# A change to a kernel

A Trainium2 kernel in raw Bass. Each change is traced through the code before it is run; then its result is given, and at the end why.

## The inputs

From the reference program:

~~~python
D_MODEL = 1024
BATCH = 1
SEQ = 256
DEPTH = 1
D_MIX = D_MODEL
ATTN_HEADS = 8
HEAD_DIM = 64
D_ATTN = ATTN_HEADS * HEAD_DIM
CONV_GROUPS = 8
D_CONV = D_MIX - D_ATTN
CONV_WIDTH = 3
IDX_HEADS = 8
IDX_DIM = 64
MAX_TOPK = 256
Q_BLOCK = 128
PEER_HEADS = 8
PEER_KEYS = 128
PEER_EXPERTS = PEER_KEYS * PEER_KEYS
PEER_HALF = 128
PEER_QDIM = 2 * PEER_HALF
PEER_TOPK = 16
EPS = 1e-6
SPLITS = [D_ATTN, D_ATTN, D_ATTN, D_CONV, D_CONV, D_CONV, IDX_HEADS * IDX_DIM, IDX_DIM, IDX_HEADS]
D_IN = sum(SPLITS)
DEPTH_2 = 2
N_Q_HEADS = 8
N_KV_HEADS = 2
ATTN_WIDTH = N_Q_HEADS * HEAD_DIM
KV_WIDTH = N_KV_HEADS * HEAD_DIM
WINDOW = 128
ATTN_BLOCK = 128
GMLP_GROUPS = 4
GMLP_GROUP_DIM = 128
GMLP_WIDTH = GMLP_GROUPS * GMLP_GROUP_DIM
CHUNK = 128
SPLITS_2 = (ATTN_WIDTH, KV_WIDTH, KV_WIDTH, ATTN_WIDTH,
          GMLP_WIDTH, GMLP_WIDTH, GMLP_WIDTH, D_MODEL, D_MODEL)
IN_WIDTH = sum(SPLITS_2)
ALPHA = (2 * DEPTH_2) ** 0.25
BETA = (8 * DEPTH_2) ** -0.25
LN_EPS = 1e-5
def setup_inputs(seed=0):
    out = dict(first_inputs(seed))
    for name, value in second_inputs(seed + 1).items():
        if name != "x":
            out[name + "_2"] = value
    return out
def setup_inputs(seed=0):
    import zlib
    import numpy as np
    out = dict(_drawn_inputs(seed))
    spreads = {}
    factors = {'norm2_w': 3.552,
     'q_norm_w': 8.0,
     'k_norm_w': 8.0,
     'conv_b': 8.0,
     'attn_out_norm_w': 4.049,
     'conv_out_norm_w': 4.512,
     'b_in_2': 8.0,
     'attn_sinks_2': 58.396,
     'gmlp_ln_g_2': 64.0,
     'gmlp_ln_b_2': 64.0,
     'b_spatial_2': 29.177,
     'b_out_2': 3.041}
    for name, (base, spread) in spreads.items():
        noise = np.random.default_rng([zlib.crc32(name.encode()), seed]).standard_normal(out[name].shape)
        drawn = base * np.exp(spread * noise) if base else spread * noise
        out[name] = __import__('jax').numpy.asarray(drawn.astype(out[name].dtype))
    for name, factor in factors.items():
        out[name] = (out[name] * factor).astype(out[name].dtype)
    return out
~~~

## The kernel

This version passes the check below. Parts that the changes do not touch are left out, as marked.

~~~python
from collections import namedtuple
from contextlib import ExitStack
import concourse.bass as bass
from concourse import mybir
ALU = mybir.AluOpType
ACT = mybir.ActivationFunctionType
AX = mybir.AxisListType.X
F32 = mybir.dt.float32
F32R = mybir.dt.float32r
I32 = mybir.dt.int32
U32 = mybir.dt.uint32
P = 128
T = 256
NT = T // P
D = 1024
KC = D // P
# ... lines 17 to 21 left out
EXPERT_HEADS, KEYS, PICKS = 8, 128, 16
# ... lines 23 to 27 left out
RING = 4
# ... lines 29 to 34 left out
SLOTS, LOW_SLOTS = 12, 6
PAIRS = SLOTS - LOW_SLOTS
AHEAD = 2
EXPERTS = 4
N1W, N2W, B_ADA, CONV_W, CONV_B, ATT_W, CNV_W, Q_W, K_W, COLS = 0, 8, 16, 64, 76, 80, 84, 88, 89, 90
# ... lines 40 to 43 left out
UNITS_1 = halves("iq") + [("idx", 0, 136, KC)]
# ... lines 45 to 48 left out
def queries_of(h):
    return ("wq", h * 2 * KEYS, 2 * KEYS, KC)
# ... lines 51 to 109 left out
def uses_of_layer():
    out, piece = [], 0
    def columns(name, n, owner="a"):
# ... lines 113 to 136 left out
USES, PIECES = uses_of_layer()
# ... lines 138 to 165 left out
        at += size
    return out
LAST_PICK = NT * EXPERT_HEADS * PICKS - 1
# ... lines 169 to 174 stand in the diff
    GROUPS_BEFORE.append(GROUPS_BEFORE[-1] + len(groups_of(g)))
BY_ROWS = (0, 4, 1, 5, 2, 6, 3, 7)
WIDE_BANKS = (0, 2, 1, 3)
# ... lines 178 to 184 left out
class Chain:
    def __init__(self, eng, sem):
        self.eng, self.sem, self.n = eng, sem, 0
    def mark(self, ins):
        self.n += 1
        ins.then_inc(self.sem, 1)
    def wait(self, back=0):
        self.eng.wait_ge(self.sem, self.n - back)
    def link(self, ins):
        self.mark(ins)
        self.wait()
def build(nc, a, out):
    ctx = ExitStack()
    with ctx:
        def sb(name, shape, dt=F32):
            return ctx.enter_context(nc.sbuf_tensor(name, shape, dt))
        def sem(name):
            return ctx.enter_context(nc.semaphore(name))
# ... lines 203 to 206 left out
        low_pairs = sb("low_pairs", [P, LOW_PLACES, 2 * D])
# ... lines 208 to 212 left out
        xT = sb("xT", [P, KC, T])
        hT = sb("hT", [P, KC, T])
        work = sb("work", [P, 8192])
        wsT = sb("wsT", [P, LAYERS * 4, P])
        pq = sb("pq", [P, 2, 2, T])
        sink = sb("sink", [P, LAYERS, HEADS])
        cols = sb("cols", [P, COLS])
        lcol = sb("lcol", [P, LAYERS, LCOLS])
        mod = sb("mod", [P, 48])
        gain = sb("gain", [P, KC])
        scale_bias = sb("scale_bias", [P, KC])
        eps = sb("eps", [P, 2])
        ident = sb("ident", [P, P])
        ones = sb("ones", [P, P])
# ... lines 227 to 232 stand in the diff
        warm = sb("warm", [P, 1])
        qk_root_, inv_q, inv_k = sb("qk_root_", [P, 2, NT * HEADS]), sb("inv_q", [P, NT, HEADS]), sb("inv_k", [P, NT * HEADS])
        inv_k_T, qk_weight = sb("inv_k_T", [P, P]), sb("qk_weight", [P, 1])
        ystat = sb("ystat", [P, NT, 2])
        top8 = sb("top8", [P, NT, 8])
        bn = sb("bn", [P, NT, 6])
        mv = sb("mv", [P, NT, 2])
# ... lines 240 to 256 left out
        sq = y_place.take(KC * T).rearrange("p (c t) -> p c t", t=T)
# ... lines 258 to 277 left out
        s_all = w2.take(NT * EXPERT_HEADS * 2 * KEYS).rearrange("p (g k) -> p g k", k=2 * KEYS)
# ... lines 279 to 285 left out
        top = w3.take(PICKS)
# ... lines 287 to 291 left out
        negtop = w3.take(1)
        gate = [w3.take(PICKS) for _ in range(EXPERTS)]
        gate_sum = [w3.take(1) for _ in range(EXPERTS)]
# ... lines 295 to 299 left out
        count16 = sb("count16", [P, PICKS], I32)
        last_ada = low_pairs[:, 2, :].rearrange("p (s d) -> p s d", d=D)
        FIRST_HEADS_AT = ADA_RING * D
        own_place = {OWN_UNIT: own_unit, HELD_QUERY: low_pairs[:, 7, :]} | {n: low_pairs[:, 6, 512 * i:512 * i + 512] for i, n in enumerate(SUB_UNITS)} | \
# ... lines 304 to 312 stand in the diff
        kT = r4.take(T)
        vT = r4.take(T)
# ... lines 315 to 342 left out
        aux = ctx.enter_context(nc.psum_tensor("aux", [P, 6, 512], F32))
# ... lines 344 to 349 left out
        ada_used = sem("ada_used")
# ... lines 351 to 355 left out
        sums = sem("sums")
        mod_ready = sem("mod_ready")
        std_ready = sem("std_ready")
        h_ready, h_rounded = sem("h_ready"), sem("h_rounded")
        h_scaled = sem("h_scaled")
# ... lines 361 to 373 left out
        taken_act, taken_dve = sem("taken_act"), sem("taken_dve")
# ... lines 375 to 380 left out
            return k if l is None else l * per + k
        names = ("logits", "negmax", "probs", "p_turned", "p_out", "summed", "y_done")
# ... lines 383 to 388 stand in the diff
        h2_turned = sem("h2_turned")
        routed, gate_exp, dotted, dots_act, weighted, diag_ready = (
            sem("routed"), sem("gate_exp"), sem("dotted"), sem("dots_act"), sem("weighted"), sem("diag_ready"))
        pair_loaded = [sem(f"pair_loaded{s}") for s in range(SLOTS)]
        pair_used = sem("pair_used")
# ... lines 394 to 432 left out
        def bank_free(pe, m):
            b, j, first, _ = SEATS_1[m]
# ... lines 435 to 438 left out
        def w_wait(eng, n):
            if n in OWN_UNITS:
                eng.wait_ge(own_loaded[own_group(n)], 16 * len(OWN_GROUPS[own_group(n)]))
            else:
                eng.wait_ge(w_loaded[raw_turn(n) % RING], 16 * (raw_turn(n) // RING + 1))
        def w_slot(n):
            width, chunks = UNITS_1[n][2:] if n < N1 else (256, KC)
            z = own_place[n] if n in OWN_UNITS else wring[:, raw_turn(n) % RING, :]
            return z[:, 0:chunks * width].rearrange("p (k n) -> p k n", n=width)
# ... lines 448 to 495 left out
        def layer_raw(l, p):
            slot = wring[:, raw_turn(N1 + l * N2 + p // 2) % RING, :]
# ... lines 498 to 545 left out
        def _(sp):
            for z, done_ in zip((slice(0, HC), slice(HC, KC)), x_loaded):
                sp.dma_start(xT[:, z, :], a["xT"][:, z, :]).then_inc(done_, 16)
            def load_ada(n):
                place, turn, was = ada_place(n)
                if was is not None:
                    sp.wait_ge(ada_used, was + 1)
                sp.dma_start(ada[:, place, :], a["w_ada"][ada_column(n)]).then_inc(ada_loaded[place], 16)
            def load_unit(n):
                src = a["w1"][:, AT_1[n]:AT_1[n + 1]]
                if n in OWN_UNITS:
                    sp.dma_start(own_place[n], src).then_inc(own_loaded[own_group(n)], 16)
                else:
                    s = raw_turn(n) % RING
                    sp.dma_start(wring[:, s, 0:AT_1[n + 1] - AT_1[n]], src).then_inc(w_loaded[s], 16)
# ... lines 561 to 564 left out
            for n in LOAD_ORDER:
                if n == FIRST_HEADS[0]:
                    sp.wait_ge(att1["p_turned"], 6)
                if n == FIRST_HEADS[1]:
                    sp.wait_ge(att1["summed"], 1)
                if n == FIRST_HEADS[2]:
                    sp.wait_ge(att1["summed"], NT)
                if n == LOAD_ORDER[-1]:
                    sp.wait_ge(proj, M1)
                    sp.dma_start(last_ada, a["w_ada"][RING_TILES:].rearrange("n p d -> p n d")).then_inc(last_ada_loaded, 16)
                    load_unit(HELD_QUERY)
                    sp.wait_ge(sums, 1 + NT)
                    for own in SUB_UNITS:
                        load_unit(own)
                if raw_turn(n) >= RING and n not in OWN_UNITS:
                    was = raw_unit(raw_turn(n) - RING)
                    if was < BATCH:
                        sp.wait_ge(proj, 2 * was + 2)
                    elif was < MIX_UNITS:
                        split_wait(sp, last_piece(was, PIECES_1))
                    else:
                        sp.wait_ge(queries, UNITS_1[was][1] // P + 2)
# ... lines 587 to 589 left out
            sp.wait_ge(queries, 2 * EXPERT_HEADS)
            sp.wait_ge(expert_scores, EXPERT_HEADS)
            def load_rows(dst, name, l, done):
                sp.dma_start(dst, a[name][l:l + 1].partition_broadcast(P).rearrange("p o d -> p (o d)")).then_inc(done, 16)
            for l in range(LAYERS):
# ... lines 595 to 604 stand in the diff
                        load_rows(late_rows, "late_rows", 0, late_rows_loaded)
                    if l == 0 and n == 6:
                        load_rows(brow.rearrange("p l n -> p (l n)"), "brow", 0, brow_loaded)
                    if n == 10:
                        if l == 0:
                            sp.wait_ge(x0_turned, 2 * NT)
                        else:
                            wait_emptied(sp, l - 1, use("gg", 3))
                        load_rows(gate_rows, "gate_rows", l, gate_rows_loaded)
                    if n == 17:
                        sp.wait_ge(att2["summed"], l * NT + NT)
                        load_rows(norm_rows, "norm_rows", l, norm_rows_loaded)
                        if l + 1 < LAYERS:
                            sp.wait_ge(x0_taken, 2 * NT)
                            sp.wait_ge(vn_ready, l * NT + NT)
                            load_rows(late_rows, "late_rows", l + 1, late_rows_loaded)
                    if unit - RING >= N1:
                        was, q = divmod(unit - RING - N1, N2)
                        wait_lo(sp, was, 2 * q)
                        wait_lo(sp, was, 2 * q + 1)
                    s = raw_turn(unit) % RING
                    sp.dma_start(wring[:, s, :], a["w2"][l, n]).then_inc(w_loaded[s], 16)
            for t in range(NT):
                for c in range(2):
                    sp.wait_ge(x_normed, (LAYERS - 1) * 2 * NT + 2 * t + c + 1)
                    sp.dma_start(out[tile_of(t), half(c)], res[:, t, half(c)]).then_inc(stored, 16)
            sp.wait_ge(stored, 16 * 2 * NT)
        @block.gpsimd
        def _(pool):
            chain = Chain(pool, pool_chain)
            pool.memset(eps[:, 0:1], RMS_EPS).then_inc(const_ready, 1)
            pool.memset(eps[:, 1:2], LN_EPS).then_inc(const_ready, 1)
            pool.memset(ones[:, :], 1.0).then_inc(const_ready, 1)
            pool.memset(mean[:, :], 1.0 / D).then_inc(const_ready, 1)
# ... lines 639 to 661 left out
                pool.wait_ge(taken_act, base + 4 + c + 1)
                pool.tensor_tensor(u[:, c, 2:], u[:, c, 2:], cc[:, c, :], ALU.mult).then_inc(u_ready, 1)
            for g in range(NT * EXPERT_HEADS):
# ... lines 665 to 682 stand in the diff
                                          base=P, pattern=[[0, HEADS], [-1, T]], channel_multiplier=1))
            pool.affine_select(out=bias8[:, :, :], in_=bias8[:, :, :], compare_op=ALU.is_ge, fill=MASKED,
                               base=-1, pattern=[[0, HEADS], [1, T]], channel_multiplier=-1).then_inc(bias_ready, 1)
            for l in range(1, LAYERS):
                pool.wait_ge(late_rows_loaded, 16 * (l + 1))
                pool.wait_ge(x_normed, l * 2 * NT)
                for t in range(NT):
                    pool.wait_ge(x_turned, (l - 1) * 2 * NT + 2 * t + 2)
                    chain.link(pool.tensor_scalar(res[:, t, :], res[:, t, :], ALPHA, None, ALU.mult))
                    pool.tensor_tensor(res[:, t, :], res[:, t, :], out_row, ALU.add).then_inc(residual, 1)
        @block.scalar
        def _(act):
            chain = Chain(act, act_chain)
            act.dma_start(cbc[0:1, :], a["c"]).then_inc(c_loaded, 16)
            act.dma_start(cols[:, :], a["cols"]).then_inc(cols_loaded, 16)
# ... lines 698 to 703 left out
            nc.scalar.activation(scale_bias[:, :], cols[:, B_ADA + KC:B_ADA + 2 * KC], ACT.Identity, bias=ones[:, 0:1]).then_inc(mod_ready, 1)
            act.wait_ge(mod_ready, 1)
            act.wait_ge(sums, 1)
            nc.scalar.activation(rstd[:, :], aux[:, 0, 0:T], ACT.Sqrt, bias=eps[:, 0:1], scale=1.0 / D).then_inc(std_ready, 1)
# ... lines 708 to 712 left out
            for c in range(KC):
                act.wait_ge(ada_used, 2 * c + 2)
                nc.scalar.activation(gain[:, c:c + 1], mod[:, KC + c:KC + c + 1], ACT.Identity, bias=scale_bias[:, c:c + 1]).then_inc(mod_ready, 1)
                nc.scalar.activation(mod[:, c:c + 1], mod[:, c:c + 1], ACT.Identity, bias=cols[:, B_ADA + c:B_ADA + c + 1]).then_inc(mod_ready, 1)
                act.wait_ge(h_scaled, c + 1)
# ... lines 718 to 767 left out
            def exps(s, buf, t, l=None, scale=None, heads=range(HEADS)):
                act.wait_ge(s["negmax"], at(l, NT, t + 1))
                for h in heads:
                    nc.scalar.activation(probs(buf, t, h), probs(buf, t, h), ACT.Exp, bias=smax[:, t, h:h + 1],
                                         scale=scale[:, t, h:h + 1] if scale is not None else 1.0, accum_out=ssum[:, t, h:h + 1]).then_inc(s["probs"], 1)
# ... lines 773 to 792 left out
            for c in range(HC):
                act.wait_ge(conv_y, c + 1)
                nc.scalar.activation(sq[:, c, :], cc[:, c, :], ACT.Square).then_inc(conv_sq, 1)
            nc.scalar.activation(warm[:, :], eps[:, 0:1], ACT.Sqrt)
            p_out(att1, pt_buf, 1)
            def y_root(t):
                act.wait_ge(att1["y_out"], t + 1)
                nc.scalar.activation(qn[:, 2 * t:2 * t + 2, :].rearrange("p c t -> p (c t)"), ytok[:, t, :], ACT.Square, accum_out=ystat[:, t, 0:1]).then_inc(att1["y_sq"], 1)
                act.wait_ge(att1["y_sq"], t + 1)
                nc.scalar.activation(ystat[:, t, 1:2], ystat[:, t, 0:1], ACT.Sqrt, bias=eps[:, 0:1], scale=1.0 / 512) \
                    .then_inc(att1["y_std"], 1)
            def y_hi_part(t):
                ts = slice(t * P, (t + 1) * P)
                act.wait_ge(att1["y_turned"], t + 1)
                for c in range(HC):
                    nc.scalar.activation(yaT[:, c, ts], aux[:, 2 + t, c * P:(c + 1) * P], ACT.Copy,
                                         scale=cols[:, ATT_W + c:ATT_W + c + 1]).then_inc(att1["y_done"], 1)
                act.wait_ge(att1["y_done"], (t + 1) * HC)
                nc.scalar.copy(xh[:, 0:HC, ts], yaT[:, :, ts]).then_inc(mix_hi, 1)
            act.wait_ge(conv_sum, 1)
            nc.scalar.activation(rstd[:, :], conv_sums, ACT.Sqrt, bias=eps[:, 0:1], scale=1.0 / 512).then_inc(conv_std, 1)
            y_root(0)
            round_to(27)
            for c in range(HC):
                act.wait_ge(conv_done, c + 1)
                nc.scalar.copy(xh[:, HC + c, :], cc[:, c, :]).then_inc(mix_hi, 1)
            round_to(28)
            y_root(1)
            y_hi_part(0)
# ... lines 822 to 846 stand in the diff
                        act.wait_ge(expert_scores, h - 1)
# ... lines 848 to 871 stand in the diff
                    nc.scalar.copy(quarter(xh, t, c), quarter(xT, t, c)).then_inc(xh_ready, 1)
            for g in range(NT * EXPERT_HEADS):
                for k, (first, size) in enumerate(groups_of(g)):
                    some = slice(first, first + size)
                    act.wait_ge(dotted, g * PICKS + first + size)
                    nc.scalar.activation(act_dots[g % 2][:, some], dots[g % 2][:, some], ACT.Gelu_apprx_tanh).then_inc(dots_act, 1)
                    act.wait_ge(weighted, GROUPS_BEFORE[g] + k + 1)
                    for j in range(first, first + size):
                        if g:
                            act.wait_ge(pair_used, (g - 1) * PICKS + j + 1)
                        nc.scalar.activation(diag[:, j, :], ident[:, :], ACT.Copy, scale=weight[g % 2][:, j:j + 1]).then_inc(diag_ready, 1)
# ... lines 883 to 887 left out
                    if g == LAST_GROUP and first == 8:
                        act.wait_ge(pair_used, WHI_PICKS)
# ... lines 890 to 892 left out
                    if g == LAST_GROUP and first == 12:
                        act.wait_ge(pair_used, XH_PICKS)
# ... lines 895 to 899 left out
            for l in range(LAYERS):
                def col(n):
                    return lcol[:, l, n:n + 1]
                def take_pair(u, dst, func, bias):
                    wait_filled(act, l, u)
                    nc.scalar.activation(dst[0], bank(u)[:, 0:T], func, bias=col(bias[0]))
                    nc.scalar.activation(dst[1], bank(u)[:, T:], func, bias=col(bias[1])).then_inc(emptied["a"], 1)
# ... lines 907 to 990 left out
        def _(pe):
            mm = nc.tensor.matmul
            chunk = [0]
            piece = [0]
            def next_pieces(n):
                first = piece[0]
# ... lines 997 to 1038 left out
            def keep_busy(n, b):
                pe.wait_ge(const_ready, 13)
                for _ in range(n):
                    mm(aux[:, b, 0:2 * P], ident[:, :], wsT[:, 0:2, :].rearrange("p g t -> p (g t)"), start=True, stop=True)
# ... lines 1043 to 1161 left out
            turn_p(att1, p_buf)
            def v_of_head(h, k):
                return v1[:, k, head1(h) * DH:(head1(h) + 1) * DH]
            sum_v(att1, pt_buf, v_of_head, tiles=(0, ))
            bank_free(pe, M1 - KC + 2)
            for c in range(HC):
                pe.wait_ge(conv_sq, c + 1)
# ... lines 1169 to 1174 stand in the diff
            chunk[0], piece[0] = out_0 + HELD, first_piece + HELD
            def held_out(n, k):
                hi, lo = parts(first_piece + n)
# ... lines 1178 to 1185 left out
            turn_y(att1, ytok, tiles=(1, ))
# ... lines 1187 to 1189 left out
                for k in range(HC, KC):
                    held_out(n, k)
            for n in range(HELD):
# ... lines 1193 to 1201 stand in the diff
                            ins.then_inc(sums, 1)
# ... lines 1203 to 1210 stand in the diff
                ins.then_inc(h2_turned, 1)
            def score_query(h):
# ... lines 1213 to 1219 stand in the diff
                    for k in range(KC):
                        ins = mm(aux[:, 4 + s, ts], w[:, k, s * P:(s + 1) * P], hT[:, k, ts], start=(k == 0), stop=(k == KC - 1))
                    ins.then_inc(queries, 1)
            def score_keys(h):
                n = UNITS_1.index(keys_of(h - h % 2))
                w_wait(pe, n)
                w = w_slot(n)
# ... lines 1227 to 1233 stand in the diff
                ins.then_inc(expert_scores, 1)
            def sum_pair(t, n):
                pe.wait_ge(diag_ready, n + 1)
                for c in range(KC):
# ... lines 1238 to 1257 stand in the diff
                    pe.wait_ge(x_split, l * 2 * NT + 2 * t + c + 1)
                return xh, xl, ready
            def rows_pass(l, u, hi, lo, ready, at_=None, last_piece_behind=None):
                ts, last = tile_of(USES[u].tile), 2 * len(USES[u].pieces) - 1
                for i, p in enumerate(USES[u].pieces):
# ... lines 1263 to 1270 left out
                    for j in range(2):
                        k = 2 * i + j
                        if k % 4 == 0:
                            ready(k // 4)
                        mm(bank(u), hi[:, k, ts], w_hi_[:, j, :], start=(k == 0), stop=False)
# ... lines 1276 to 1288 stand in the diff
                score_keys(h)
            for g in range(NT * EXPERT_HEADS):
                if g == EXPERT_HEADS - AHEAD - 1:
                    pe.wait_ge(scores_out, EXPERT_HEADS)
                    turn_h2(1)
                for k, (first, size) in enumerate(groups_of(g)):
                    for j in range(first, first + size):
# ... lines 1296 to 1394 left out
        def _(dve):
            v = nc.vector
            chain = Chain(dve, dve_chain)
            def ada_dots(lo, hi):
                for n in range(lo, hi):
# ... lines 1400 to 1402 left out
                    v.tensor_tensor_reduce(tile, tile, cbc, 1.0, 0.0, ALU.mult, ALU.add,
                                           mod[:, ada_column(n):ada_column(n) + 1]).then_inc(ada_used, 1)
            def ada_bias(lo, hi):
                dve.wait_ge(ada_used, hi)
                chain.link(v.tensor_tensor(mod[:, lo:hi], mod[:, lo:hi], cols[:, B_ADA + lo:B_ADA + hi], ALU.add))
            def last_ada_tiles():
                dve.wait_ge(last_ada_loaded, 16)
                for c in range(LAST_TILES):
                    tile = last_ada[:, c, :]
                    v.tensor_tensor_reduce(tile, tile, cbc, 1.0, 0.0, ALU.mult, ALU.add,
                                           mod[:, RING_TILES + c:RING_TILES + c + 1]).then_inc(last_ada_used, 1)
                dve.wait_ge(ada_used, RING_TILES)
                dve.wait_ge(last_ada_used, LAST_TILES)
                chain.link(v.tensor_tensor(mod[:, LAST_ADA:], mod[:, LAST_ADA:], cols[:, B_ADA + LAST_ADA:B_ADA + 6 * KC], ALU.add))
            def part(n):
# ... lines 1418 to 1431 stand in the diff
            dve.wait_ge(c_silu, 2)
            lowered = [0]
# ... lines 1434 to 1437 left out
            def h_low(c):
                dve.wait_ge(h_rounded, c + 1)
                v.tensor_tensor(xl[:, c, :], hT[:, c, :], full(xh[:, c, :]), ALU.subtract).then_inc(h_split, 1)
            dve.wait_ge(const_ready, 3)
            def scale_h(lo, hi):
                for c in range(lo, hi):
                    v.scalar_tensor_tensor(hT[:, c, :], xT[:, c, :], cols[:, N1W + c:N1W + c + 1], rstd[:, :], ALU.mult, ALU.mult).then_inc(h_scaled, 1)
            ada_dots(0, 3)
            dve.wait_ge(std_ready, 1)
# ... lines 1447 to 1488 left out
            for t in range(NT):
                chain.wait(back=1)
                chain.mark(v.tensor_tensor(keep[t], score[t], left[t], ALU.is_gt))
            for t in range(NT):
                chain.wait(back=1 - t)
# ... lines 1494 to 1501 left out
            v.reciprocal(inv_k[:, :], qk_root_[:, 1, :]).then_inc(qk_inv, 1)
            chain.wait()
# ... lines 1504 to 1509 left out
            chain.wait()
# ... lines 1511 to 1514 left out
            def mask_logits(s, buf, bias, t, l=None, scale=ATT_SCALE):
                for h in heads_of(t):
                    dve.wait_ge(s["logits"], at(l, 6, banks_done(t, h)))
                    chain.mark(v.tensor_tensor_reduce(probs(buf, t, h), logit_bank(t, h), bias(t, h), scale, LOW,
                                                      ALU.add, ALU.max, smax[:, t, h:h + 1]))
                chain.wait()
# ... lines 1521 to 1526 stand in the diff
                v.scalar_tensor_tensor(smax[:, t, :], smax[:, t, :], -1.0, inv_q[:, t, :], ALU.mult, ALU.mult).then_inc(att1["negmax"], 1)
                if t:
                    ada_dots(34, 36)
                low_to(22 + 2 * t)
            def over_sums(s, y, t, l=None):
                chain.link(v.reciprocal(ssum[:, t, :], ssum[:, t, :]))
# ... lines 1533 to 1540 left out
            for tap in (1, 0):
                for c in range(HC):
                    chain.wait(back=HC - 1)
# ... lines 1544 to 1546 left out
            for c in range(HC):
                dve.wait_ge(taken_act, base + 8 + c + 1)
                chain.wait(back=HC - 1 - c)
# ... lines 1550 to 1552 left out
            def y_over_sums(t):
                dve.wait_ge(att1["probs"], (t + 1) * HEADS)
                over_sums(att1, ytok, t).then_inc(att1["y_out"], 1)
            def y_normed(t):
                dve.wait_ge(att1["y_std"], t + 1)
                chain.link(v.reciprocal(ystat[:, t, 1:2], ystat[:, t, 1:2]))
                v.tensor_scalar(ytok[:, t, :], ytok[:, t, :], ystat[:, t, 1:2], None, ALU.mult).then_inc(att1["y_ready"], 1)
# ... lines 1560 to 1562 left out
            def y_low(t):
                ts = slice(t * P, (t + 1) * P)
                dve.wait_ge(mix_hi, HC + t + 1)
                v.tensor_tensor(xl[:, 0:HC, ts], yaT[:, :, ts], full(xh[:, 0:HC, ts]), ALU.subtract).then_inc(mix_split, 1)
# ... lines 1567 to 1578 left out
            conv_low(3)
            y_normed(1)
            low_to(28)
# ... lines 1582 to 1588 stand in the diff
                    low_to(28 + c)
                m = M1 - KC + c
                chunk_wait(dve, m)
                if c < KC - 1:
                    v.scalar_tensor_tensor(xT[:, c, :], chunk_out(m), mod[:, 2 * KC + c:2 * KC + c + 1], xT[:, c, :], ALU.mult, ALU.add) \
                        .then_inc(taken_dve, 1)
                    if c in (2, 3):
                        ada_dots(38 + c, 39 + c)
                    elif c in (4, 5):
                        ada_dots(34 + 2 * c, 36 + 2 * c)
                else:
                    for t in range(NT):
# ... lines 1601 to 1609 stand in the diff
                n = len(lists)
                for half in range(2):
                    hs = slice(8 * half, 8 * half + 8)
                    for k, (src, rest, values, index) in enumerate(lists):
                        if half:
                            chain.wait(back=2 * (n - 1) - k)
                        chain.mark(v.max(values[:, hs], rest if half else src))
                    for k, (src, rest, values, index) in enumerate(lists):
                        chain.wait(back=n - 1 + (k if half == 0 else 0))
                        chain.mark(v.max_index(index[:, hs], values[:, hs], rest if half else src))
                        if half == 0:
# ... lines 1621 to 1628 stand in the diff
            def route_pairs(g):
                chain.link(v.tensor_tensor(combo.rearrange("p (k n) -> p k n", n=PICKS),
                                           half_top[:, 0, :].unsqueeze(2).broadcast_to([P, PICKS, PICKS]),
                                           half_top[:, 1, :].unsqueeze(1).broadcast_to([P, PICKS, PICKS]), ALU.add))
# ... lines 1633 to 1639 stand in the diff
                rows_ = hit.rearrange("p s k n -> p (s k) n")
                chain.link(v.tensor_tensor(rows_, count16[:, :].unsqueeze(1).broadcast_to([P, 2 * PICKS, PICKS]),
                                           flat2(place).unsqueeze(2).broadcast_to([P, 2 * PICKS, PICKS]), ALU.is_equal))
                chain.link(v.tensor_tensor(hit, hit, half_idx.unsqueeze(2).broadcast_to([P, 2, PICKS, PICKS]), ALU.mult))
                chain.link(v.tensor_reduce(flat2(picked), rows_, AX, ALU.add))
                if g >= EXPERTS:
                    dve.wait_ge(pair_used, (g - EXPERTS + 1) * PICKS)
                v.scalar_tensor_tensor(expert[g % EXPERTS], picked[:, 0, :], float(KEYS), picked[:, 1, :], ALU.mult, ALU.add).then_inc(routed, 1)
            def route(g):
                route_halves(g)
                route_pairs(g)
# ... lines 1651 to 1657 stand in the diff
            def weigh(g, k, first, size):
                some = slice(first, first + size)
                dve.wait_ge(dots_act, GROUPS_BEFORE[g] + k + 1)
                v.scalar_tensor_tensor(weight[g % 2][:, some], act_dots[g % 2][:, some], gate_inv[g % EXPERTS], gate[g % EXPERTS][:, some],
                                       ALU.mult, ALU.mult).then_inc(weighted, 1)
            def x0_low(t):
                for c in range(2):
                    dve.wait_ge(xh_ready, 2 * t + c + 1)
                    v.tensor_tensor(quarter(xl, t, c), quarter(xT, t, c), full(quarter(xh, t, c)), ALU.subtract).then_inc(x_split, 1)
            def join(t):
                for c in range(KC):
                    x = xT[:, c, t * P:(t + 1) * P]
# ... lines 1670 to 1675 stand in the diff
            for g in range(NT * EXPERT_HEADS):
                t, nxt = g // EXPERT_HEADS, g + AHEAD
                if g % EXPERT_HEADS == 0:
                    dve.wait_ge(h2_turned, t + 1)
                dve.wait_ge(gate_exp, g + 1)
                chain.link(v.reciprocal(gate_inv[g % EXPERTS], gate_sum[g % EXPERTS]))
                for k, (first, size) in enumerate(groups_of(g)):
# ... lines 1683 to 1696 left out
                    if g == LAST_GROUP and first == 11:
                        dve.wait_ge(pair_used, WLO_PICKS)
# ... lines 1699 to 1701 left out
                    if g == LAST_GROUP and first == 13:
                        dve.wait_ge(pair_used, XL_PICKS)
                        x0_low(0)
                if g == EXPERT_HEADS + 1:
                    dve.wait_ge(pair_used, EXPERT_HEADS * PICKS)
                    join(0)
            layer_lo(dve, 0, 2, 3)
            dve.wait_ge(pair_used, LAST_PICK + 1)
# ... lines 1710 to 1937 left out
~~~

## The check

Each version is built for the chip and then run in the instruction-level simulator with its race detector on. The run must end, and the outputs must be finite and agree with the reference within bounds. A version can fail by a data race, a semaphore race, a deadlock, NaN or inf, wrong values, a read of memory that it has not written, or a refusal by the build. The simulator fills memory that was never written with NaN and refuses most reads of bytes that still belong to an earlier tile. The race detector takes semaphore waits and drains, with what follows from them, as order. Queue order serves between TensorE's matmuls and transposes, except in the row-tile case below; on another engine it does not order a compute instruction's write after an earlier compute instruction's read, whatever the distance. It also counts as data races, when nothing orders them, two engines on one PSUM bank and 32-partition quadrant, reads included; two matmuls from different row tiles of one tiling mode into one bank and quadrant; and two Pool instructions in which different Q7 cores both read or both write the same 16 partitions, the cores being counted from each operand's start partition. A wait on an engine's compute instruction covers its earlier compute instructions. Most reads of SBUF or PSUM bytes last written under another tensor's name are refused, padding included.

## Change 1, to the kernel above

~~~diff
--- before.py
+++ after.py
@@ -169,6 +169,13 @@
 LOW_PICKS = LAST_PICK // SLOTS * SLOTS
 WHI_PICKS, WLO_PICKS, XH_PICKS, XL_PICKS = [LOW_PICKS - LOW_SLOTS + n for n in (2, 4, 5, 6)]
 LAST_GROUP = NT * EXPERT_HEADS - 1
+EARLY_HEADS = 2
+FIRST_ORDER = (0, 1, 6, 7, 9, 10, 11, 2, 3, 4, 8, 5)
+LAST_ROUND = LAST_PICK // SLOTS * SLOTS - SLOTS
+def slot(n):
+    return n % SLOTS if n >= LAST_ROUND else FIRST_ORDER[n % SLOTS]
+def pick_ahead_in_slot(n):
+    return max(m for m in range(n - 2 * SLOTS, n) if m >= 0 and slot(m) == slot(n))
 assert LAST_PICK % SLOTS < PAIRS
 GROUPS_BEFORE = [0]
 for g in range(NT * EXPERT_HEADS):
@@ -227,6 +234,7 @@
         mean = sb("mean", [P, P])
         blk = sb("blk", [P, P])
         rstd = sb("rstd", [P, T])
+        shift_query, token_rms = sb("shift_query", [P, 2]), sb("token_rms", [P, 1])
         smax = sb("smax", [P, NT, HEADS])
         ssum = sb("ssum", [P, NT, HEADS])
         ssink = sb("ssink", [P, NT, HEADS])
@@ -304,9 +312,9 @@
             {n: flat[:, FIRST_HEADS_AT + 2 * D * i:FIRST_HEADS_AT + 2 * D * i + AT_1[n + 1] - AT_1[n]] for i, n in enumerate(FIRST_HEADS)}
         LAST_ADA = 5 * KC
         LAST_TILES = ADA_TILES - RING_TILES
-        LAST_ADA_SLOT = PAIRS - 1
+        FIRST_QUERY_SLOTS, KEYS_SLOT, CONDITION_SLOT, LAST_ADA_SLOT = (2, 3), 4, 5, PAIRS + 2
         def pair(n):
-            k = n % SLOTS
+            k = slot(n)
             return rows[:, k, :] if k < PAIRS else low_pairs[:, k - PAIRS, :]
         r4 = Area(flat)
         qT = r4.take(HC * T).rearrange("p (c t) -> p c t", t=T)
@@ -383,6 +391,7 @@
         att1 = {s: sem(f"att1_{s}") for s in names + ("y_ready", "y_out", "y_sq", "y_std", "y_turned")}
         att2 = {s: sem(f"att2_{s}") for s in names + ("sink_in", "sink_exp", "p_normed")}
         queries, queries_out = sem("queries"), sem("queries_out")
+        gained, shift_queries, shift_queries_out = sem("gained"), sem("shift_queries"), sem("shift_queries_out")
         early_added, early_query, early_query_out, early_scores, early_scores_out = (
             sem("early_added"), sem("early_query"), sem("early_query_out"), sem("early_scores"), sem("early_scores_out"))
         expert_scores, scores_out = sem("expert_scores"), sem("scores_out")
@@ -595,10 +604,10 @@
                 for n in range(N2):
                     unit = N1 + l * N2 + n
                     if l == 0 and n == 1:
-                        sp.wait_ge(pair_loaded[(LAST_PICK - 2) % SLOTS], 16 * ((LAST_PICK - 2) // SLOTS + 1))
+                        sp.wait_ge(pair_loaded[slot(LAST_PICK - 2)], 16 * ((LAST_PICK - 2) // SLOTS + 1))
                     if l == 0 and n == 2:
                         load_rows(vg_rows.rearrange("p l f -> p (l f)"), "vg_rows", 0, vg_rows_loaded)
-                        sp.wait_ge(pair_loaded[LAST_PICK % SLOTS], 16 * (LAST_PICK // SLOTS + 1))
+                        sp.wait_ge(pair_loaded[slot(LAST_PICK)], 16 * (LAST_PICK // SLOTS + 1))
                     if l == 0 and n == 4:
                         sp.wait_ge(routed, NT * EXPERT_HEADS)
                         sp.wait_ge(gate_exp, NT * EXPERT_HEADS)
@@ -665,18 +674,19 @@
                 pool.wait_ge(routed, g + 1)
                 for j in range(PICKS):
                     n = g * PICKS + j
-                    if n in (2, 3):
-                        pool.wait_ge(queries, 2 * n - 2)
-                    if n == 4:
+                    k = slot(n)
+                    if n >= SLOTS:
+                        pool.wait_ge(pair_used, pick_ahead_in_slot(n) + 1)
+                    elif k in FIRST_QUERY_SLOTS:
+                        pool.wait_ge(queries, 2 * FIRST_QUERY_SLOTS.index(k) + 2)
+                    elif k == KEYS_SLOT:
                         pool.wait_ge(expert_scores, 2)
-                    if n == LAST_ADA_SLOT:
+                    elif k in (LAST_ADA_SLOT, CONDITION_SLOT):
                         pool.wait_ge(last_ada_used, LAST_TILES)
-                    if n >= SLOTS:
-                        pool.wait_ge(pair_used, n - SLOTS + 1)
                     pool.indirect_dma_start(
                         out=pair(n), out_offset=None, in_=a["peer_uv"],
                         in_offset=bass.IndirectOffsetOnAxis(ap=expert[g % EXPERTS][:, j:j + 1], axis=0)) \
-                        .then_inc(pair_loaded[n % SLOTS], 16)
+                        .then_inc(pair_loaded[k], 16)
             pool.iota(distance, pattern=[[-1, T]], base=P, channel_multiplier=1).then_inc(bias_iota, 1)
             pool.wait_ge(bias_lin, HEADS)
             chain.link(pool.affine_select(out=bias8[:, :, :], in_=bias8[:, :, :], compare_op=ALU.is_ge, fill=MASKED,
@@ -822,25 +832,32 @@
             y_hi_part(1)
             round_to(29)
             halves_ = [slice(t * P, (t + 1) * P) for t in range(NT)]
+            def times_gain(t, c):
+                nc.scalar.activation(hT[:, c, halves_[t]], xT[:, c, halves_[t]], ACT.Copy, scale=gain[:, c:c + 1]).then_inc(gained, 1)
+            act.wait_ge(shift_queries, 1)
+            nc.scalar.copy(shift_query[:, :], aux[:, 0, 0:2]).then_inc(shift_queries_out, 1)
+            act.wait_ge(mod_ready, 2 * KC + 3)
             for c in range(KC - 1):
                 act.wait_ge(taken_dve, c + 1)
                 nc.scalar.activation(sq[:, c, :], xT[:, c, :], ACT.Square).then_inc(squares, 1)
                 if c in (1, 3):
                     round_to(31 if c == 1 else 32)
+                times_gain(0, c)
             act.wait_ge(early_added, 1)
             nc.scalar.activation(sq[:, KC - 1, 0:P], xT[:, KC - 1, 0:P], ACT.Square).then_inc(squares, 1)
+            times_gain(0, KC - 1)
             act.wait_ge(taken_dve, KC)
             nc.scalar.activation(sq[:, KC - 1, P:T], xT[:, KC - 1, P:T], ACT.Square).then_inc(squares, 1)
             for t, ts in enumerate(halves_):
                 act.wait_ge(sums, 2 + t)
                 nc.scalar.activation(rstd[:, ts], aux[:, 2 + t, 0:P], ACT.Sqrt, bias=eps[:, 0:1], scale=1.0 / D).then_inc(std_ready, 1)
             def shift(t):
+                act.wait_ge(h_scaled, KC + t + 1)
                 for c in range(KC):
-                    act.wait_ge(h_scaled, (1 + t) * KC + c + 1)
                     h = hT[:, c, halves_[t]]
                     nc.scalar.activation(h, h, ACT.Identity, bias=mod[:, 3 * KC + c:3 * KC + c + 1]).then_inc(h_ready, 1)
             def score_query(h):
-                ts = slice(P if h == 0 else 0, T)
+                ts = slice(P if h < EARLY_HEADS else 0, T)
                 for s in range(2):
                     act.wait_ge(queries, 2 * h + s + 1)
                     if h >= 2:
@@ -848,24 +865,34 @@
                     nc.scalar.copy(pq[:, h % 2, s, ts], aux[:, 4 + s, ts]).then_inc(queries_out, 1)
             def score_out(h):
                 act.wait_ge(expert_scores, h + 1)
-                first = 1 if h == 0 else 0
+                first = 1 if h < EARLY_HEADS else 0
                 nc.scalar.copy(s_all[:, h + first * EXPERT_HEADS::EXPERT_HEADS, :],
                                aux[:, h % 2, first * 2 * KEYS:].rearrange("p (n k) -> p n k", k=2 * KEYS)).then_inc(scores_out, 1)
-            shift(0)
-            for s in range(2):
-                act.wait_ge(early_query, s + 1)
-                nc.scalar.copy(pq[:, 0, s, 0:P], aux[:, 4 + s, 0:P]).then_inc(early_query_out, 1)
             act.wait_ge(early_scores, 1)
             nc.scalar.copy(s_all[:, 0, :], aux[:, 0, 0:2 * KEYS]).then_inc(early_scores_out, 1)
+            act.wait_ge(sums, 2 + NT)
+            nc.scalar.activation(token_rms[:, :], aux[:, 1, 0:1], ACT.Sqrt, bias=eps[:, 0:1], scale=1.0 / D).then_inc(std_ready, 1)
+            for c in range(KC):
+                times_gain(1, c)
+            shift(0)
             shift(1)
+            for s in range(2):
+                act.wait_ge(early_query, 2 + s + 1)
+                nc.scalar.copy(pq[:, 1, s, 0:P], aux[:, 4 + s, 0:P]).then_inc(early_query_out, 1)
+            act.wait_ge(early_scores, 2)
+            nc.scalar.copy(s_all[:, 1, :], aux[:, 1, 0:2 * KEYS]).then_inc(early_scores_out, 1)
             def gate_exps(g):
                 act.wait_ge(routed, g + 1)
-                nc.scalar.activation(gate[g % EXPERTS], top, ACT.Exp, bias=negtop, accum_out=gate_sum[g % EXPERTS]).then_inc(gate_exp, 1)
-            for h in range(AHEAD + 1):
-                score_query(h)
-                score_out(h)
-                if h:
-                    gate_exps(h - 1)
+                nc.scalar.activation(gate[g % EXPERTS], top, ACT.Exp, bias=negtop, scale=token_rms[:, 0:1] if g == 0 else 1.0,
+                                     accum_out=gate_sum[g % EXPERTS]).then_inc(gate_exp, 1)
+            score_query(0)
+            gate_exps(0)
+            score_out(0)
+            score_query(1)
+            score_out(1)
+            gate_exps(1)
+            score_query(2)
+            score_out(2)
             def x0_hi(t):
                 for c in range(2):
                     act.wait_ge(x_ready, t * KC + 4 * c + 4)
@@ -1169,6 +1196,15 @@
                 ins = mm(conv_sums, ones[:, :], sq[:, c, :], start=(c == 0), stop=(c == HC - 1))
             ins.then_inc(conv_sum, 1)
             sum_v(att1, pt_buf, v_of_head, tiles=(1, ))
+            first_query = UNITS_1.index(queries_of(0))
+            w_wait(pe, first_query)
+            pe.wait_ge(mod_ready, 2 * KC + 2)
+            pe.wait_ge(att1["y_out"], 1)
+            for s in range(2):
+                for k in range(KC):
+                    ins = mm(aux[:, 0, s:s + 1], w_slot(first_query)[:, k, s * P:(s + 1) * P], mod[:, 3 * KC + k:3 * KC + k + 1],
+                             start=(k == 0), stop=(k == KC - 1))
+            ins.then_inc(shift_queries, 1)
             turn_y(att1, ytok, tiles=(0, ))
             mixed_in = input_parts(mix_split, lambda k: k - HC + 1 if k >= HC else HC + NT)
             out_0, first_piece = chunk[0], piece[0]
@@ -1193,9 +1229,9 @@
                 for k in range(HC):
                     ins = held_out(n, k)
                 ins.then_inc(proj, 1)
-            def out_sums(*columns):
+            def out_sums(*columns, tiles=range(NT)):
                 for k in columns:
-                    for t in range(NT):
+                    for t in tiles:
                         pe.wait_ge(squares, k + 1 if k < KC - 1 else KC + t)
                         ins = mm(aux[:, 2 + t, 0:P], ones[:, :], sq[:, k, t * P:(t + 1) * P], start=(k == 0), stop=(k == KC - 1))
                         if k == KC - 1:
@@ -1203,8 +1239,23 @@
             whole(mixed_in, 2)
             out_sums(0, 1, 2, 3)
             whole(mixed_in, 2)
-            out_sums(4, 5)
-            out_sums(6, 7)
+            def early_products(*columns):
+                for k in columns:
+                    pe.wait_ge(gained, k + 1)
+                    for s in range(2):
+                        ins = mm(aux[:, 4 + s, 0:P], w_slot(first_query)[:, k, s * P:(s + 1) * P], hT[:, k, 0:P], start=(k == 0), stop=(k == KC - 1))
+                        if k == KC - 1:
+                            ins.then_inc(early_query, 1)
+            def token_sums():
+                pe.wait_ge(att1["y_out"], NT)
+                for k in range(KC):
+                    ins = mm(aux[:, 1, 0:1], sq[:, k, 0:P], ones[:, 0:1], start=(k == 0), stop=(k == KC - 1))
+                ins.then_inc(sums, 1)
+            out_sums(4, 5, tiles=(0, ))
+            early_products(*range(6))
+            out_sums(6, 7, tiles=(0, ))
+            early_products(6, 7)
+            out_sums(*range(4, KC), tiles=(1, ))
             def turn_h2(t):
                 for c in range(KC):
                     ins = nc.tensor.transpose(h2_tok[t][:, c * P:(c + 1) * P], hT[:, c, t * P:(t + 1) * P], ident[:, :])
@@ -1213,7 +1264,7 @@
                 n = UNITS_1.index(queries_of(h))
                 w_wait(pe, n)
                 w = w_slot(n)
-                ts = slice(P if h == 0 else 0, T)
+                ts = slice(P if h < EARLY_HEADS else 0, T)
                 for s in range(2):
                     if h:
                         pe.wait_ge(queries_out, 2 * h + s - 1)
@@ -1227,7 +1278,9 @@
                 pe.wait_ge(queries_out, 2 * h + 2)
                 if h >= 2:
                     pe.wait_ge(scores_out, h - 1)
-                for t in range(1 if h == 0 else 0, NT):
+                if h < EARLY_HEADS:
+                    pe.wait_ge(early_scores_out, h + 1)
+                for t in range(1 if h < EARLY_HEADS else 0, NT):
                     for s in range(2):
                         ins = mm(aux[:, h % 2, (2 * t + s) * KEYS:(2 * t + s + 1) * KEYS], pq[:, h % 2, s, t * P:(t + 1) * P],
                                  w[:, 0, (2 * (h % 2) + s) * KEYS:(2 * (h % 2) + s + 1) * KEYS], start=True, stop=True)
@@ -1238,20 +1291,20 @@
                     ins = mm(peer_sum[t][:, c * P:(c + 1) * P], pair(n)[:, D + c * P:D + (c + 1) * P], diag[:, n % PICKS, :],
                              start=(n % (EXPERT_HEADS * PICKS) == 0 and c % 4 == 0), stop=False, skip_group_check=True)
                 ins.then_inc(pair_used, 1)
-            def early_scores_of_head_0():
-                w_wait(pe, UNITS_1.index(queries_of(0)))
-                w = w_slot(UNITS_1.index(queries_of(0)))
+            def early_query_of_head_1():
+                w_wait(pe, UNITS_1.index(queries_of(1)))
+                w = w_slot(UNITS_1.index(queries_of(1)))
                 for s in range(2):
                     for k in range(KC):
-                        if s == 0:
-                            pe.wait_ge(h_ready, KC + k + 1)
                         ins = mm(aux[:, 4 + s, 0:P], w[:, k, s * P:(s + 1) * P], hT[:, k, 0:P], start=(k == 0), stop=(k == KC - 1))
                     ins.then_inc(early_query, 1)
+            def early_scores_of(h):
                 n = UNITS_1.index(keys_of(0))
                 w_wait(pe, n)
                 for s in range(2):
-                    pe.wait_ge(early_query_out, s + 1)
-                    ins = mm(aux[:, 0, s * KEYS:(s + 1) * KEYS], pq[:, 0, s, 0:P], w_slot(n)[:, 0, s * KEYS:(s + 1) * KEYS], start=True, stop=True)
+                    pe.wait_ge(early_query_out, 2 * h + s + 1)
+                    ins = mm(aux[:, h, s * KEYS:(s + 1) * KEYS], pq[:, h, s, 0:P], w_slot(n)[:, 0, (2 * h + s) * KEYS:(2 * h + s + 1) * KEYS],
+                             start=True, stop=True)
                 ins.then_inc(early_scores, 1)
             def x_tile(l, t):
                 def ready(c):
@@ -1276,13 +1329,15 @@
                         mm(bank(u), lo[:, k, ts], w_hi_[:, j, :], start=False, stop=False)
                         ins = mm(bank(u), hi[:, k, ts], w_lo_[:, j, :], start=False, stop=(k == last))
                     ins.then_inc(steps, 1)
-            keep_busy(4, 1)
-            early_scores_of_head_0()
+            early_scores_of(0)
+            token_sums()
             pe.wait_ge(taken_dve, KC)
+            pe.wait_ge(h_ready, 2 * KC)
             turn_h2(0)
+            early_query_of_head_1()
+            early_scores_of(1)
             pe.wait_ge(h_ready, 3 * KC)
             score_query(0)
-            pe.wait_ge(early_scores_out, 1)
             score_keys(0)
             for h in range(1, AHEAD + 1):
                 score_query(h)
@@ -1418,14 +1473,15 @@
                 return mod[:, n * KC:(n + 1) * KC]
             def second_gain():
                 chain.link(v.tensor_scalar(gain[:, :], part(4), 1.0, None, ALU.add))
-                chain.link(v.tensor_tensor(gain[:, :], gain[:, :], cols[:, N2W:N2W + KC], ALU.mult))
-            def second_norm():
-                for t in range(NT):
-                    ts = slice(t * P, (t + 1) * P)
-                    dve.wait_ge(std_ready, 2 + t)
-                    chain.link(v.reciprocal(rstd[:, ts], rstd[:, ts]))
-                    for c in range(KC):
-                        v.scalar_tensor_tensor(hT[:, c, ts], xT[:, c, ts], gain[:, c:c + 1], rstd[:, ts], ALU.mult, ALU.mult).then_inc(h_scaled, 1)
+                v.tensor_tensor(gain[:, :], gain[:, :], cols[:, N2W:N2W + KC], ALU.mult).then_inc(mod_ready, 1)
+            def second_root(t):
+                dve.wait_ge(std_ready, 2 + t)
+                chain.mark(v.reciprocal(rstd[:, t * P:(t + 1) * P], rstd[:, t * P:(t + 1) * P]))
+            def second_norm(t):
+                ts = slice(t * P, (t + 1) * P)
+                dve.wait_ge(gained, (t + 1) * KC)
+                chain.wait()
+                v.tensor_tensor(hT[:, :, ts], hT[:, :, ts], rstd[:, ts].unsqueeze(1).broadcast_to([P, KC, P]), ALU.mult).then_inc(h_scaled, 1)
             for z, x_in in zip((slice(0, HC), slice(HC, KC)), x_loaded):
                 dve.wait_ge(x_in, 16)
                 v.tensor_tensor(sq[:, z, :], xT[:, z, :], xT[:, z, :], ALU.mult).then_inc(x_squares, 1)
@@ -1521,6 +1577,8 @@
             low_to(20)
             ada_dots(31, 34)
             ada_bias(2 * KC, 3 * KC)
+            dve.wait_ge(ada_used, 4 * KC)
+            v.tensor_tensor(mod[:, 3 * KC:4 * KC], mod[:, 3 * KC:4 * KC], cols[:, B_ADA + 3 * KC:B_ADA + 4 * KC], ALU.add).then_inc(mod_ready, 1)
             dve.wait_ge(keep_ready, 2)
             for t in range(NT):
                 mask_logits(att1, p_buf, lambda t, h: keep[t], t, scale=1.0)
@@ -1582,7 +1640,7 @@
             y_low(0)
             y_low(1)
             ada_dots(38, 40)
-            ada_bias(3 * KC, 5 * KC)
+            ada_bias(4 * KC, 5 * KC)
             second_gain()
             for c in range(KC):
                 if c in (2, 4):
@@ -1601,9 +1659,13 @@
                         ts = slice(t * P, (t + 1) * P)
                         v.scalar_tensor_tensor(xT[:, c, ts], chunk_out(m)[:, ts], mod[:, 2 * KC + c:2 * KC + c + 1], xT[:, c, ts], ALU.mult, ALU.add) \
                             .then_inc(taken_dve if t else early_added, 1)
-            dve.wait_ge(early_added, 1)
-            dve.wait_ge(taken_dve, KC)
-            second_norm()
+            dve.wait_ge(std_ready, 2)
+            dve.wait_ge(shift_queries_out, 1)
+            for s in range(2):
+                dve.wait_ge(early_query, s + 1)
+                v.scalar_tensor_tensor(pq[:, 0, s, 0:P], rstd[:, 0:P], shift_query[:, s:s + 1], aux[:, 4 + s, 0:P], ALU.mult, ALU.add) \
+                    .then_inc(early_query_out, 1)
+            second_root(0)
             def flat2(ap):
                 return ap.rearrange("p s k -> p (s k)")
             def top16(*lists):
@@ -1621,8 +1683,8 @@
                             chain.mark(v.match_replace(rest, values[:, hs], src, LOW))
                 chain.wait()
             def route_halves(g):
-                if g == 0:
-                    dve.wait_ge(early_scores_out, 1)
+                if g < EARLY_HEADS:
+                    dve.wait_ge(early_scores_out, g + 1)
                 else:
                     dve.wait_ge(scores_out, min(g, EXPERT_HEADS - 1) + 1)
                 top16(*[(s_all[:, g, s * KEYS:(s + 1) * KEYS], s_left[:, s, :], half_top[:, s, :], half_idx[:, s, :]) for s in range(2)])
@@ -1633,7 +1695,12 @@
                 if g:
                     dve.wait_ge(gate_exp, g)
                 top16((combo, combo_left, top, pos))
-                chain.mark(v.tensor_scalar(negtop, top[:, 0:1], -1.0, None, ALU.mult))
+                if g == 0:
+                    dve.wait_ge(std_ready, 2 + NT)
+                    chain.link(v.reciprocal(token_rms[:, :], token_rms[:, :]))
+                    chain.mark(v.tensor_scalar(negtop, top[:, 0:1], token_rms[:, 0:1], -1.0, ALU.mult, ALU.mult))
+                else:
+                    chain.mark(v.tensor_scalar(negtop, top[:, 0:1], -1.0, None, ALU.mult))
             def route_experts(g):
                 chain.mark(v.tensor_scalar(place[:, 0, :], pos, 4, None, ALU.logical_shift_right))
                 chain.link(v.tensor_scalar(place[:, 1, :], pos, PICKS - 1, None, ALU.bitwise_and))
@@ -1651,7 +1718,7 @@
                 route_experts(g)
             def dot(g, j):
                 n = g * PICKS + j
-                dve.wait_ge(pair_loaded[n % SLOTS], 16 * (n // SLOTS + 1))
+                dve.wait_ge(pair_loaded[slot(n)], 16 * (n // SLOTS + 1))
                 row = pair(n)[:, 0:D]
                 v.tensor_tensor_reduce(row, row, h2_tok[g // EXPERT_HEADS], 1.0, 0.0, ALU.mult, ALU.add,
                                        dots[g % 2][:, j:j + 1]).then_inc(dotted, 1)
@@ -1670,6 +1737,10 @@
                     v.scalar_tensor_tensor(x, peer_sum[t][:, c * P:(c + 1) * P], mod[:, 5 * KC + c:5 * KC + c + 1], x, ALU.mult, ALU.add) \
                         .then_inc(x_ready, 1)
             route(0)
+            for t in range(NT):
+                second_norm(t)
+                if t == 0:
+                    second_root(1)
             last_ada_tiles()
             for g in range(1, AHEAD):
                 route(g)
~~~

### Trace

1. Hunks in order.
   - Slot map: `FIRST_ORDER`, `LAST_ROUND`, `slot`, `pick_ahead_in_slot`.
   - New SBUF: `shift_query` [P,2], `token_rms` [P,1].
   - Slot constants and `pair(n)` use `slot(n)`.
   - New semaphores `gained`, `shift_queries`, `shift_queries_out`.
   - SP: two `pair_loaded` waits use `slot`. Pool: gather waits are chosen by slot.
   - ScalarE: `times_gain` writes `hT`. It copies `shift_query` from bank 0, takes the root into `token_rms`, has one `h_scaled` wait per tile, and a changed early head 0/1 sequence.
   - PE: `shift_queries` into bank 0, `out_sums` per tile, `early_products` into banks 4 and 5, `token_sums` into bank 1, early head 1.
   - DVE: earlier bias of `mod` 24:32, `second_gain` increments `mod_ready`, `second_root`/`second_norm` are split, a `pq` product reads `rstd` and PSUM, `negtop` is scaled, `dot` uses `slot`.

2. Slot map. `LAST_PICK` = 255, so `LAST_ROUND` = 252 - 12 = 240. Each round of 12 below 240 is a permutation, so slot k receives one gather per round and `16 * (n // SLOTS + 1)` stays exact. Pick 12 (slot 0) finds pick 0. Pick 120 finds 108. At 242 the slot is 2, held before by the pick at index 7 of round 228, so 235: the wait is `pair_used` 236. At 245, slot 5 gives 239, so 240. Pick 255 finds 243. Picks up to 239 were issued before, so no cycle appears. Picks 246 to 251 still occupy slots 6 to 11, which agrees with `WHI_PICKS` to `XL_PICKS` (248, 250, 251, 252).

3. First round: 0, 1, 6, 7, 9, 10, 11, 2, 3, 4, 8, 5. Slot 2 waits `queries` 2, slot 3 waits 4, slot 4 waits `expert_scores` 2, slots 8 and 5 wait `last_ada_used`. `last_ada` is `low_pairs[:, 2, :]`, which is slot 6 + 2 = 8, matching `LAST_ADA_SLOT`. Slots 6, 7, 9, 10 and 11 now start after `routed` alone. Can an older tenant of them still be read? The layout of `low_pairs` is mostly left out. `routed` follows `early_scores_out`, hence PE's earlier matmuls, so the output projection has finished reading.

4. `mod_ready` counts. ScalarE gives 1 + 2*8 = 17, DVE's shift bias makes 18 and the gain 19. PE waits `2 * KC + 2` = 18 and ScalarE waits 19. Both match. The bias of columns 24:32 is preceded by `dve.wait_ge(ada_used, 4 * KC)`, and `ada_dots(31, 34)` has already been issued, so 32 is reachable.

5. `hT` of tile 0. ScalarE writes `times_gain(0, c)` and PE reads it after `gained` k + 1. DVE then overwrites it in `second_norm(0)`. Could that write pass PE's reads? DVE has earlier waited `early_query` 1 and 2, whose increments sit on the k = 7 products, so all 16 products are covered. `shift` waits `h_scaled` 8 + t + 1, which fits 8 first-norm increments plus one per tile.

6. Early query of head 0. DVE waits `std_ready` 2, `shift_queries_out` 1, then `early_query` s + 1, and issues for s = 0 and 1:
   `v.scalar_tensor_tensor(pq[:, 0, s, 0:P], rstd[:, 0:P], shift_query[:, s:s + 1], aux[:, 4 + s, 0:P], ALU.mult, ALU.add)`.
   There is one PSUM tensor and one SBUF tensor plus a pointer scalar, legal on VectorE. The value is W(gain·x) + std·(W·shift), which is std times the true query; `token_rms` later divides the scores in the softmax by std. The top-k order is unchanged by a positive factor, so the arithmetic holds.

7. The next DVE instruction is `second_root(0)`: `dve.wait_ge(std_ready, 2 + t)` with t = 0, then `v.reciprocal(rstd[:, t * P:(t + 1) * P], ...)`, which writes `rstd[:, 0:128]`. The two products of step 6 read exactly `rstd[:, 0:128]`. What orders the write after those reads? The only wait between is `std_ready` 2, already satisfied before the products and raised by ScalarE. The products increment `early_query_out`, and DVE does not wait on that semaphore here. They carry no `chain.mark`, and no `chain.wait()` precedes the reciprocal; `chain` could not cover them anyway.

8. Does queue order close step 7? The check says that on an engine other than TensorE queue order does not order a write after an earlier read, whatever the distance. The Trainium skill's VectorE page likewise calls the drain after an operation a start-to-start gap and not a visibility fence. No drain instruction is printed between them. The write-after-read on `rstd[:, 0:P]` is therefore unordered on every schedule. In the old code `second_norm` took the reciprocal with `chain.link`, and no DVE instruction had read this root beforehand.

9. `second_norm(t)` reads `rstd` after `chain.wait()`, which covers the marked reciprocal. For t = 1, `second_root(1)` writes columns 128:256, disjoint from the first tile. `negtop` follows `chain.link` on `token_rms`; that closes.

10. `sq` after `sums` 3. `token_sums` reads `sq[:, k, 0:P]` after both `out_sums` tiles, so `sums` is already 3 (1 + NT). SP meanwhile does `sp.wait_ge(sums, 1 + NT)` and loads `SUB_UNITS` into `low_pairs[:, 6, ...]`. With `proj` M1 already waited, that wait appears to protect only `sq`. If `y_place` lies on that place, the loads race with `token_sums`. The line that sets `y_place` is left out, so this remains a suspicion.

11. Banks. `shift_queries` waits `y_out` 1 before bank 0, and `token_sums` waits `y_out` 2 before bank 1. Bank 0 is then copied by ScalarE. PE's `early_scores(0)` rewrites it after `early_query_out`, which follows DVE's wait on `shift_queries_out`. Banks 4 and 5 may hold late projection chunks in `SEATS_1`; that table is left out.

12. Progress. `early_scores(0)` needs `early_query_out` 1 and 2 from DVE. DVE needs `std_ready` 2, from `sums` 2, raised by `out_sums(6, 7, tiles=(0, ))`. It then needs `early_query` 2, issued next by PE. `token_sums` gives `sums` 4, ScalarE then gives `std_ready` 4, and `route_pairs(0)` waits `2 + NT` = 4. No cycle is found.

13. Weighing. The certain fault is step 7: DVE's in-place reciprocal of `rstd[:, 0:P]` is not ordered after DVE's own two reads for `pq`. Step 10 is a second possible race of the same class, met at about the same time. Slots, counts and arithmetic hold where printed. The forecast is a data-race report on `rstd`.

Verdict before the run: it fails with a data race (chance of passing: 7 in 100).

### Result

The version failed with a data race.

~~~text
RaceCondition: Single-core race (core 0)
WRITE(low_pairs) without proper synchronization with prior op READ(low_pairs) which is PE instruction #1011, but this WRITE is only synchronized with PE instructions through #1008. The current op is SDMA packets on HWDGE queue of SP (qSPDynamicHW) engines 0,1,2,3,4,5,6,7,8,9,10,11,12,13,14,15 (#76 on engine 0).
Prior Instruction I-4339 :  PE Matmult wait:S[att1_y_out]>=2 out=[dt.float32@aux_set+512:[[3072, 128], [1, 1]]] in=[dt.float32@ones_set:[[128, 128], [1, 1]], dt.float32@low_pairs_set+12288:[[16384, 128], [1, 128]]] start_tensor_calc=True stop_tensor_calc=False tile_size=(128, 128) tile_position=(0, 0) 
Current Instruction I-189 :  SP DMACopy wait:S[sums]>=3 out=[dt.float32@low_pairs_set+12288:[[16384, 128], [1, 512]]] in=[dt.float32@in_w1_set+44608:[[56384, 128], [1, 512]]] queue=qSPDynamicHW mode=Copy oob_is_err=True cce_op=AluOpType.bypass single_packet=False ant_dge_precooked=True  update:S[own_loaded1]+=16
~~~

## Trying a fix

Step 10: `token_sums` (I-4339, PE #1011) reads `sq` at `low_pairs` offset 12288 = 6 * 2048, while I-189 waits only `sums` 3, covering PE through #1008. SP needs `token_sums`'s own increment, `sums` 4. Step 7's unordered `rstd` write can be ordered by a wait for `early_query_out` 2.

~~~diff
--- before.py
+++ after.py
@@ -583,5 +583,5 @@
                     sp.dma_start(last_ada, a["w_ada"][RING_TILES:].rearrange("n p d -> p n d")).then_inc(last_ada_loaded, 16)
                     load_unit(HELD_QUERY)
-                    sp.wait_ge(sums, 1 + NT)
+                    sp.wait_ge(sums, 2 + NT)
                     for own in SUB_UNITS:
                         load_unit(own)
@@ -1666,4 +1666,5 @@
                 v.scalar_tensor_tensor(pq[:, 0, s, 0:P], rstd[:, 0:P], shift_query[:, s:s + 1], aux[:, 4 + s, 0:P], ALU.mult, ALU.add) \
                     .then_inc(early_query_out, 1)
+            dve.wait_ge(early_query_out, 2)
             second_root(0)
             def flat2(ap):
~~~

Waiting for `sums` 4 puts every `token_sums` read before the loads of `SUB_UNITS`. The wait on `early_query_out` orders both `rstd` reads before the reciprocal; its later increments follow through `h_scaled` and `h_ready`. The new risk is a cycle: `early_scores(0)` needs its keys before `sums` 4, but those are likely in `FIRST_HEADS`, loaded earlier. The early gathers into `low_pairs` may still hide a race over left-out tenants. Chance of passing: 77 in 100.

The patched version passed the check.

The pass confirms that waiting for `sums` 4 cures the reported race and brings no deadlock; the patched version was not run on a chip. No run shows the need of the wait on `early_query_out`; the check's rule that queue order on DVE does not order a write after an earlier read asks for a wait or an explicit drain there. Given up is the overlap of the `SUB_UNITS` loads with `token_sums`. That the keys lie in `FIRST_HEADS` was a guess at left-out lines.

## Why change 1 failed

By the check, a write after another engine's read needs order that follows from semaphore waits or drains. Before the change, `1 + NT` covered the last reader of `sq`, in `out_sums`; `token_sums` then became a later one.

A chip would be exposed too (not run). The Trainium skill's architecture page says engines synchronize only through semaphores, so the load could replace squares before PE reads them and spoil `token_rms`, hence group 0's gate.

The trace in hindsight. The outcome was reached mainly by a cause that the run did not report: step 13 ranked the `rstd` reciprocal first. Step 10 had the true pair, but left it as a suspicion because the `y_place` line is left out; the message settles that doubt.

Step 13's forecast of a report on `rstd` is false, and its "The certain fault is step 7" is not shown by a run: none reported `rstd`. Step 8 calls the write "unordered on every schedule". The printed lines and the stated rule on queue order support that reading, but the patched version carries a wait there, so its pass does not prove the fault.

Steps 3 and 11 leave parts open on left-out lines; the pass shows no report there.

To carry over. When a change adds a reader of a buffer after the semaphore count that released its bytes, recheck that every later write of the bytes is ordered after the new reader, including DMA loads that reuse the bytes through another view; here moving the release from `1 + NT` to `2 + NT` gave that order.
